# A change to a kernel

A Trainium2 kernel in raw Bass. Each change is traced through the code before it is run; then its result is given, and at the end why.

## The inputs

From the reference program:

~~~python
D_MODEL = 2048
BATCH = 1
SEQ = 256
DEPTH = 2
GRID_W = 64
CTX_LEN = 256
EPS = 1e-6
NA_HEADS = 16
NA_HEAD_DIM = 128
NA_WIDTH = NA_HEADS * NA_HEAD_DIM
NA_KH = 8
NA_KW = 16
SSD_HEAD_DIM = 64
SSD_WIDTH = D_MODEL
SSD_HEADS = SSD_WIDTH // SSD_HEAD_DIM
SSD_GROUPS = 8
SSD_HPG = SSD_HEADS // SSD_GROUPS
SSD_STATE = 128
SSD_CONV = 5
SSD_CHUNK = 128
SSD_XBC = SSD_WIDTH + 2 * SSD_GROUPS * SSD_STATE
SC_WIDTH = D_MODEL
SC_CONV = 3
MIX_WIDTH = NA_WIDTH + SSD_WIDTH
COL_Q = 0
COL_GATE_A = COL_Q + NA_WIDTH
COL_Z = COL_GATE_A + NA_WIDTH
COL_K = COL_Z + SSD_WIDTH
COL_V = COL_K + NA_WIDTH
COL_XBC = COL_V + NA_WIDTH
COL_DT = COL_XBC + SSD_XBC
EVEN_IN = COL_DT + 2 * SSD_HEADS
ODD_IN = 4 * SC_WIDTH
N_EVEN = (DEPTH + 1) // 2
N_ODD = DEPTH // 2
DEPTH_2 = 1
CHUNK = 64
Q_BLOCK = 128
HEAD_DIM = 128
D_MIX = D_MODEL
D_SB = D_MIX // 2
D_CH = D_MIX - D_SB
N_HEADS_SB = D_SB // HEAD_DIM
N_HEADS_CH = D_CH // HEAD_DIM
LEFT_CHUNKS = 8
BAND = LEFT_CHUNKS + 1
REL_CLIP = 256
def setup_inputs(seed=0):
    out = dict(first_inputs(seed))
    for name, value in second_inputs(seed + 1).items():
        if name != "x":
            out[name + "_2"] = value
    return out
def setup_inputs(seed=0):
    import zlib
    import numpy as np
    out = dict(_drawn_inputs(seed))
    spreads = {}
    factors = {'ctx': 2.874,
     'ssd_conv_b': 7.522,
     'ssd_d': 7.229,
     'ssd_norm_g': 4.451,
     'q_norm_g': 8.0,
     'k_norm_g': 8.0,
     'na_rpb': 8.0,
     'norm_g_2': 6.776,
     'q_norm_g_2': 8.0,
     'k_norm_g_2': 8.0,
     'rel_bias_2': 8.0}
    for name, (base, spread) in spreads.items():
        noise = np.random.default_rng([zlib.crc32(name.encode()), seed]).standard_normal(out[name].shape)
        drawn = base * np.exp(spread * noise) if base else spread * noise
        out[name] = jnp.asarray(drawn.astype(out[name].dtype))
    for name, factor in factors.items():
        out[name] = (out[name] * factor).astype(out[name].dtype)
    return out
~~~

## The kernel

This version passes the check below. Parts that the changes do not touch are left out, as marked.

~~~python
from contextlib import ExitStack
import concourse.bass as bass
import numpy as np
from concourse import mybir
F32 = mybir.dt.float32
ALU = mybir.AluOpType
ACT = mybir.ActivationFunctionType
AX = mybir.AxisListType
ds = bass.ds
P = 128
D = 2048
DC = D // P
# ... lines 13 to 17 left out
TILE = 256
SLOTS = 4
COL_Q, COL_GATE, COL_Z, COL_K, COL_V, COL_X = (n * D for n in range(6))
# ... lines 21 to 25 left out
RELN = 320
# ... lines 27 to 34 left out
COLUMN = {}
# ... lines 36 to 56 left out
def wait(eng, sem, value):
    if not (isinstance(value, int) and value <= 0):
        eng.wait_ge(sem, value)
class Chain:
    def __init__(self, eng, sem, base, steps):
        self.eng, self.sem, self.base, self.steps, self.n = eng, sem, base, steps, 0
    def link(self, ins):
        ins.then_inc(self.sem, 1)
        self.n += 1
# ... lines 66 to 75 stand in the diff
def program(nc, ctx, ins, out, scratch):
    def sb(name, *shape):
        return ctx.enter_context(nc.sbuf_tensor(name, [P, *shape], F32))
    def sem(name):
        return ctx.enter_context(nc.semaphore(name))
    w = [sb(f"w{s}", DC, TILE) for s in range(SLOTS)]
    cst = sb("cst", N_CONSTS)
    hT = sb("hT", DC, T + TC)
    xT = sb("xT", DC, T)
    yT = sb("yT", 2 * DC, T)
    cxT = yT[:, DC:2 * DC, :]
    colp = sb("colp", 4 * P)
    mod = sb("mod", 2, 48, 2)
    amp = sb("amp", 3, DC)
# ... lines 90 to 94 left out
    class Lay:
        def __init__(self, region, size):
            self.region, self.size, self.at = region, size, 0
        def __call__(self, *shape):
            n = int(np.prod(shape))
            v = self.region[:, self.at:self.at + n]
            self.at += n
            assert self.at <= self.size, self.at
# ... lines 103 to 106 left out
    bank = [ctx.enter_context(nc.psum_tensor(f"bank{i}", [P, 512], F32)) for i in range(6)]
# ... lines 108 to 111 left out
    def col(name, i=0):
        return colp[:, ds(COLUMN[name] + i, 1)]
    IDENT, ANTI, ONES, BIG_GE = const("ident"), const("anti"), const("ones"), const("big_ge")
    LE, GE, LT, GT = const("le"), const("ge"), const("lt"), const("gt")
    def chunk(t, c):
        return t[:, ds(c, 1), :].rearrange("p a b -> p (a b)")
    def both_diagonals(ap):
        return ap.rearrange("p (a b) -> p a b", a=4)[:, 0:4:3, :]
    L = Lay(work, WORK)
# ... lines 121 to 126 stand in the diff
    rsn = L(3, T + TC)
    graw, gexp, gsil = L(2, T), L(2, T), L(2, T)
    vtok = L(4, TILE)
    prob = L(2, T + TC)
    probT = L(4, T)
# ... lines 132 to 134 left out
    L = Lay(work, WORK)
# ... lines 136 to 152 left out
    L = Lay(w3, DC * TILE)
    wdt = L(DC, NDT)
    L.at = 0
# ... lines 156 to 159 left out
    L = Lay(work, WORK)
# ... lines 161 to 163 left out
    L = Lay(work, WORK)
# ... lines 165 to 183 left out
    PHASES = [("na", 8, 6, [1, 2, 4, 6]), ("ssd", 8, 6, [2, 4, 6, 6]), ("out", 4, 2, [1, 1, 2, 2]),
              ("sc", 8, 4, [1, 2, 3, 4]), ("sco", 2, 4, [1, 2, 3, 4]), ("sb", 4, 4, [1, 2, 3, 4]),
              ("ch", 4, 4, [1, 2, 3, 4]), ("out2", 2, 4, [1, 2, 3, 4])]
    ADA_IT = 6
    BANKS, GROUPS, EARLIER = {}, {}, {}
    b, g, before = 0, 2 * ADA_IT, None
    for ph in PHASES:
        BANKS[ph[0]], GROUPS[ph[0]], EARLIER[ph[0]] = b, g, before
        b, g, before = b + ph[1] * ph[2], g + ph[1], ph
# ... lines 193 to 199 stand in the diff
        sem(n) for n in ("cols_pe", "cols_dve", "c_exp", "c_silu", "ada_full", "mod_ready"))
    xt_pe, xt_dve = sem("xt_pe"), sem("xt_dve")
    norm_sq, norm_sum, norm_mm, norm_rs, norm_mul, norm_out = (
        sem(f"norm_{n}") for n in ("sq", "sum", "mm", "rs", "mul", "out"))
    act_link, dve_link, ssd_sq, ssd_ln, sb_e = (sem(n) for n in ("act_link", "dve_link", "ssd_sq", "ssd_ln", "sb_e"))
    def names(prefix, *which):
        return [sem(f"{prefix}_{n}") for n in which]
# ... lines 207 to 210 left out
    (s_conv, s_exp, s_silu, s_pads, s_xt, s_xtk, s_xe, s_cb, s_st, s_h, s_dd, s_ed, s_wm, s_yi, s_ys, s_t1, s_yz,
     s_rz, s_yn, s_ft, s_y) = names("ssd", "conv", "exp", "silu", "pads", "xt", "xtk", "xe", "cb", "st", "h", "dd",
                                    "ed", "wm", "yi", "ys", "t1", "yz", "rz", "yn", "ft", "y")
    sc_y = sem("sc_y")
# ... lines 215 to 222 left out
    def _(sp):
        sp.dma_start(cst[:, :], ins["consts"]).then_inc(consts_in, 16)
        def load(s, src):
            sp.dma_start(w[s][:, :, 0:src.shape[2]], src).then_inc(w_loaded[s], 16)
        def columns(i, start):
            return start + i * TILE if isinstance(i, int) else sp.snap(i * TILE + start)
        for s in range(SLOTS):
            load(s, w_ada[0][:, :, s * TILE:(s + 1) * TILE])
        for layer in range(2):
            with sp.Fori(1 - layer, ADA_IT) as i:
                for s in range(SLOTS):
                    at = sp.snap(i * (SLOTS * TILE) + s * TILE)
                    sp.wait_ge(ada_used, (i + layer * ADA_IT - 1) * SLOTS + s + 1)
                    load(s, w_ada[layer][:, :, ds(at, TILE)])
        def slot_free(phase, i, s):
            if isinstance(i, int) and i == 0:
                prev = EARLIER[phase]
                if prev is None:
                    return sp.wait_ge(ada_used, (2 * ADA_IT - 1) * SLOTS + s + 1)
                name, n, per, used = prev
                return sp.wait_ge(acc_full, BANKS[name] + (n - 1) * per + used[s])
            _, _, per, used = PHASE[phase]
            sp.wait_ge(acc_full, BANKS[phase] + (i - 1) * per + used[s])
        def na_biases(a):
            at = a * (2 * 465) if isinstance(a, int) else sp.snap(a * (2 * 465))
            wait(sp, na_sc, 4 * a)
            for h in range(2):
                for half in range(2):
                    src = bass.AP(ins["na_rpb"].tensor, at + h * 465 + (5 - (1 - half)) * 31 - 48,
                                  [[1, NA_COLS], [31, 6], [1, NA_COLS]])
                    sp.dma_start(hankel[half * 64:half * 64 + 64, h, :, :], src).then_inc(na_hk_in, 16)
        def na(i):
            at = [columns(i, c) for c in (COL_Q, COL_GATE, COL_K, COL_V)]
# ... lines 256 to 262 stand in the diff
            at = [columns(i, COL_X), columns(i, COL_Z)]
            half = [COL_B + i * P, COL_C + i * P] if isinstance(i, int) else [
                sp.snap(i * P + COL_B), sp.snap(i * P + COL_C)]
            slot_free("ssd", i, 0)
            load(0, w_in[:, :, ds(at[0], TILE)])
# ... lines 268 to 282 stand in the diff
                load(s, w_out[s % 2][:, :, ds(at[s // 2], TILE)])
        iterations(sp, 4, out_proj)
        def four(phase, src, starts, step, n):
            def body(i):
                at = [c + i * step if isinstance(i, int) else sp.snap(i * step + c) for c in starts]
# ... lines 288 to 294 stand in the diff
            at = a * (2 * RELN) if isinstance(a, int) else sp.snap(a * (2 * RELN))
            sp.wait_ge(ch_mask, 1)
            wait(sp, ch_sc, 4 * a)
            for h in range(2):
                for half, n in ((0, T), (1, T - 64)):
                    src = bass.AP(ins["rel_rev"].tensor, at + h * RELN + 1 + half * 64, [[1, 64], [1, n]])
                    sp.dma_start(hank2[half * 64:half * 64 + 64, h, 0:n], src).then_inc(ch_hk_in, 16)
        four("sc", w_sc, [n * D for n in range(4)], TILE, 8)
        four("sco", w_sco, [n * TILE for n in range(4)], 4 * TILE, 2)
        four("sb", w_in2, [n * 1024 for n in (0, 1, 3, 2)], TILE, 4)
        def ch(i):
            at = [4096 + n * 1024 + i * TILE if isinstance(i, int) else sp.snap(i * TILE + (4096 + n * 1024))
                  for n in (0, 1, 3, 2)]
# ... lines 308 to 314 stand in the diff
    @block.tensor
    def _(pe):
        def mm(dst, lhsT, rhs, start=True, stop=True, free=False):
            return nc.tensor.matmul(dst, lhsT, rhs, start=start, stop=stop, skip_group_check=free)
        def tr(dst, src, n=P):
            return nc.tensor.transpose(dst, src, IDENT[0:n, 0:n])
        def loaded(s, phase, i):
            g = GROUPS[phase]
            extra = 0
            if s == 1:
                extra = 16 * (i + 1) if phase == "ssd" else (16 * 8 if g > GROUPS["ssd"] else 0)
# ... lines 326 to 328 left out
        def accumulate(phase, n, i):
            k = BANKS[phase] + i * PHASE[phase][2] + n
            wait(pe, acc_free, k - 1)
            return bank[n % 2]
        def featured(dst, s, ch, width, ready=None):
            for kc in range(DC):
                if ready:
                    pe.wait_ge(norm_out, ready(kc))
                last = mm(dst, w[s][:, kc, ch * P:(ch + 1) * P], hT[:, kc, 0:width], kc == 0, kc == DC - 1)
            return last
        def tokened(dst, s, tb, width=TILE, weights=None):
            src = w[s] if weights is None else weights
            for kc in range(DC):
                last = mm(dst, hT[:, kc, tb * P:(tb + 1) * P], src[:, kc, 0:width], kc == 0, kc == DC - 1)
# ... lines 343 to 348 left out
        pe.wait_ge(x_in, 64)
        for kc in range(DC):
            if kc >= 3:
                pe.wait_ge(xt_dve, kc - 2)
            for tb in range(4):
                last = tr(bank[3 + kc % 3][:, tb * P:(tb + 1) * P], xrow[:, tb, kc * P:(kc + 1) * P])
            last.then_inc(xt_pe, 1)
# ... lines 356 to 369 stand in the diff
        norm_sums(0, T + TC)
        def na_scores(a, h):
            pe.wait_ge(na_kq, 3 * a + 3)
            pe.wait_ge(na_hk, a + 1)
            wait(pe, na_p, 4 * a + 2 * h)
# ... lines 375 to 385 left out
        def na_values(a, h):
            pe.wait_ge(na_pts, 2 * a + h + 1)
            pe.wait_ge(acc_free, BANKS["na"] + 6 * a + 6)
            wait(pe, na_y, 2 * a + h)
            for kb in range(4):
# ... lines 391 to 397 stand in the diff
            for ch in range(2):
                last = featured(dst[:, ch * T:(ch + 1) * T], 0, ch, T, (lambda kc: 2 * kc + 1) if first and ch == 0 else None)
            last.then_inc(acc_full, 1)
            if not first:
                na_scores(a, 0)
# ... lines 403 to 414 left out
            for ch in range(2):
                dst = accumulate("na", 2 + ch, i)
                if first:
                    pe.wait_ge(norm_out, 2 * DC)
# ... lines 419 to 433 left out
        iterations(pe, 8, na)
# ... lines 435 to 443 left out
        def sums_of_dt():
# ... lines 445 to 457 left out
            mm(o[:, 160:192], LT, bwd(2))
            mm(o[:, 224:256], LT, bwd(3), True, False)
            mm(o[:, 224:256], ONES, bwd(2), False, True).then_inc(d_cs, 1)
            pe.wait_ge(d_csout, 3)
            for tb in range(2):
# ... lines 463 to 469 stand in the diff
            featured(dst[:, :], 0, 0, T + TC).then_inc(acc_full, 1)
            if first:
                steps_of_dt()
            else:
                pe.wait_ge(s_xtk, g)
# ... lines 475 to 484 left out
                wait(pe, s_y, 2 * s)
                for d in range(2):
                    for jb in range(2):
                        last = mm(bank[3][:, d * TILE:(d + 1) * TILE], btk[:, jb, :], xe[:, d, jb, :], jb == 0, jb == 1)
                last.then_inc(s_st, 1)
# ... lines 490 to 499 stand in the diff
                tokened(dst[:, 0:TILE], 2, tb).then_inc(acc_full, 1)
            if not first:
                ssd_features(s)
            pe.wait_ge(s_silu, 4 * g + 3)
            if not first:
# ... lines 505 to 511 left out
        def ssd_apply(s):
            pe.wait_ge(s_h, s + 1)
            pe.wait_ge(s_xtk, s + 1)
            for ib, dst in enumerate((bank[5][:, :], wide[:, 0:512])):
                last = mm(dst, cmT[:, ib * P:(ib + 1) * P], hst)
            last.then_inc(s_ys, 1)
            wait(pe, s_yz, 1 * s)
            for r in range(4):
                pe.wait_ge(s_wm, 4 * s + r + 1)
                for ib in range(2):
                    o = ib * TILE + r * 64
                    for jb in range(2):
                        last = mm(bank[4][:, o:o + 64], wm[:, r % 2, jb * T + ib * P:jb * T + (ib + 1) * P],
                                  xtk[:, jb, r * 64:(r + 1) * 64], jb == 0, jb == 1)
                last.then_inc(s_yi, 1)
# ... lines 527 to 532 left out
        iterations(pe, 8, ssd)
# ... lines 534 to 544 left out
        ssd_apply(7)
        ssd_features(7)
        pe.wait_ge(s_y, 16)
        def out_proj(i):
            for cb in range(2):
# ... lines 550 to 552 left out
                for ch in range(2):
                    for k in range(2 * DC):
                        last = mm(dst[:, ch * T:(ch + 1) * T], w[2 * cb + k // DC][:, k % DC, ch * P:(ch + 1) * P],
                                  yT[:, k, :], k == 0, k == 2 * DC - 1)
                last.then_inc(acc_full, 1)
        iterations(pe, 4, out_proj)
        norm_sums(1, T)
        def sc(i):
            for s in range(SLOTS):
                loaded(s, "sc", i)
# ... lines 563 to 569 stand in the diff
        def out_short(phase, n):
            def body(i):
                for s in range(SLOTS):
                    loaded(s, phase, i)
                    dst = accumulate(phase, s, i)
                    for ch in range(2):
                        for kc in range(DC):
                            last = mm(dst[:, ch * T:(ch + 1) * T], w[s][:, kc, ch * P:(ch + 1) * P], yT[:, kc, :],
                                      kc == 0, kc == DC - 1)
                    last.then_inc(acc_full, 1)
                    if phase == "out2":
                        rows(4 * i + s - 1, s)
            iterations(pe, n, body)
# ... lines 583 to 589 left out
        def sb_weights(a, h):
# ... lines 591 to 598 left out
            mm(o[:, 0:P], IDENT, BIG_GE, False, False, True)
            mm(o[:, T:T + P], IDENT, BIG_GE, False, True, True).then_inc(sb_w, 1)
        def values2(phase, a, h, p_ready, src, po, y):
            pe.wait_ge(p_ready, 2 * a + h + 1)
            pe.wait_ge(acc_free, BANKS[phase] + 4 * a + 4)
            wait(pe, y, 2 * a + h)
# ... lines 605 to 611 stand in the diff
                                      lambda: (values2("sb", a, 0, sb_p, prob2, sb_po, sb_y), sb_weights(a, 1),
                                               values2("sb", a, 1, sb_p, prob2, sb_po, sb_y)))):
                project2("sb", s, i, first)
                if not first:
                    todo()
            values_of("sb", i)
        def project2(phase, n, i, first):
            dst = accumulate(phase, n, i)
            loaded(n, phase, i)
            for ch in range(2):
                last = featured(dst[:, ch * T:(ch + 1) * T], n, ch, T,
                                (lambda kc: 3 * DC + kc + 1) if first and phase == "sb" and n + ch == 0 else None)
            last.then_inc(acc_full, 1)
        def values_of(phase, i):
            dst = accumulate(phase, 3, i)
            loaded(3, phase, i)
# ... lines 628 to 630 left out
        iterations(pe, 4, sbreak)
# ... lines 632 to 644 left out
            mm(o[:, 0:T], ANTI, hank2[:, h, :], False, True).then_inc(ch_sc, 1)
        def ch_transposes(a, h):
            pe.wait_ge(ch_pn, 4 * a + 2 * h + 2)
            wait(pe, ch_pts, 2 * a + h)
            for n in range(3):
# ... lines 650 to 656 stand in the diff
                ch_scores(a, 0)
            project2("ch", 1, i, first)
            if not first:
                ch_transposes(a, 0)
                ch_scores(a, 1)
# ... lines 662 to 672 left out
        iterations(pe, 4, chband)
# ... lines 674 to 678 left out
        def rows(n, s):
            if isinstance(n, int) and n < 0:
                return
            pe.wait_ge(acc_free, BANKS["out2"] + n + 1)
# ... lines 683 to 688 left out
        out_short("out2", 2)
        rows(7, 0)
    @block.scalar
    def _(act):
# ... lines 693 to 704 left out
        for name, src in rows.items():
            at = COLUMN["sc_conv_w"] + 16 * int(name[2]) if name in ("sc0", "sc1", "sc2") else COLUMN[name]
            n = src.shape[0] // P
            act.dma_start(prm[at % P:at % P + n, at // P, :], src.rearrange("(a b) -> a b", b=P)).then_inc(params_in, 16)
            n_rows += 1
        assert n_rows == 21
        for src, at in ((ins["x"][0], 0), (ins["ctx"][0], 2)):
            for tb in range(2):
                act.dma_start(xrow[:, at + tb, :], src[tb * P:(tb + 1) * P, :]).then_inc(x_in, 16)
        act.wait_ge(cols_dve, 1)
        A(sil_e, colp[:, ds(COLUMN["c"], 32)], ACT.Exp, scale=-1.0).then_inc(c_exp, 1)
# ... lines 716 to 730 left out
        norm(0, (xT[:, :, :], cxT), lambda: act.wait_ge(xt_dve, DC))
        act.wait_ge(mod_ready, 2)
        for kc in range(DC):
            for k in range(2):
                act.wait_ge(norm_mul, 2 * kc + k + 1)
                v = hT[:, kc, k * T:(k + 1) * T]
                A(v, v, ACT.Identity, bias=mod[:, 0, kc, k:k + 1]).then_inc(norm_out, 1)
        def full(phase, n, i):
            act.wait_ge(acc_full, BANKS[phase] + i * PHASE[phase][2] + n + 1)
# ... lines 740 to 744 left out
                  accum_out=row_sum[:, qb:qb + 1]).then_inc(na_p, 1)
        def na_rms(i, n):
            act.wait_ge(na_ss, 3 * i + n + 1)
            wait(act, na_kq, 3 * i)
            A(rsn[:, n, :], bank[2][:, :], ACT.Ln, scale=1.0 / P, bias=EPS).then_inc(na_lnfree, 1)
# ... lines 750 to 756 stand in the diff
            full("na", 0, i)
            wait(act, na_kq, 3 * i)
            A(qraw.rearrange("p a b -> p (a b)"), bank[0][:, :], ACT.Copy)
            wait(act, na_ss, 3 * i)
            A(qsq.rearrange("p a b -> p (a b)"), bank[0][:, :], ACT.Square).then_inc(acc_free, 1)
# ... lines 762 to 780 left out
        iterations(act, 8, na)
# ... lines 782 to 807 left out
        def cs_rows(s):
            at = s * (4 * T) if isinstance(s, int) else act.snap(s * (4 * T))
            wait(act, s_dd, 4 * s)
            for d in range(2):
                src = bass.AP(scratch.tensor, at + d * 32 * T, [[0, P], [T, 4], [1, T]])
                act.dma_start(csb[:, d, :, :], src).then_inc(csb_in, 16)
# ... lines 814 to 820 stand in the diff
              ACT.Copy).then_inc(acc_free, 1)
        def conv_exp(g, n):
            act.wait_ge(s_conv, 4 * g + n + 1)
# ... lines 824 to 833 stand in the diff
                A(v, v, ACT.Exp).then_inc(s_ed, 1)
        def ssd_rms(s):
            act.wait_ge(s_yz, s + 1)
            for ib in range(2):
                A(zexp[:, ib, :], yz[:, ib, :], ACT.Square, accum_out=ssz[:, ib:ib + 1]).then_inc(ssd_sq, 1)
            act.wait_ge(ssd_sq, 2 * s + 2)
            A(rz, ssz, ACT.Ln, scale=1.0 / TILE, bias=EPS).then_inc(ssd_ln, 1)
# ... lines 841 to 861 stand in the diff
                A(zraw[:, tb, :], bank[tb][:, 0:TILE], ACT.Copy)
                A(zexp[:, tb, :], bank[tb][:, 0:TILE], ACT.Exp, scale=-1.0).then_inc(acc_free, 1)
            cs_rows(g)
# ... lines 865 to 870 stand in the diff
        norm(1, (xT[:, :, :],), out_done(BANKS["sc"]))
        for kc in range(DC):
            act.wait_ge(norm_mul, 2 * DC + kc + 1)
            v = hT[:, kc, 0:T]
            A(v, v, ACT.Identity, bias=mod[:, 1, kc, 0:1]).then_inc(norm_out, 1)
# ... lines 876 to 883 left out
        iterations(act, 8, sc)
# ... lines 885 to 895 left out
            act.wait_ge(sb_w, 2 * a + h + 1)
            wait(act, sb_po, 2 * a + h)
            A(prob2, bank[4][:, 0:3 * P], ACT.Exp, scale=-1.0).then_inc(sb_p, 1)
        def empty2(phase, n, i, dst, func=ACT.Copy, scale=1.0, last=True):
            r = A(dst.rearrange("p a b -> p (a b)"), bank[n % 2][:, :], func, scale=scale)
# ... lines 901 to 907 stand in the diff
            empty2("sb", 0, i, q2raw)
            if not first:
                sb_logs(a, 0)
            full("sb", 1, i)
            empty2("sb", 1, i, k2raw)
# ... lines 913 to 924 left out
        iterations(act, 4, sbreak)
# ... lines 926 to 928 left out
        sb_exp(3, 1)
        def ch_exp(a, h):
            wait(act, ch_pt, 2 * a + h)
            for qb, (lo, hi) in enumerate(((0, P), (P, 3 * P))):
                act.wait_ge(ch_max, 4 * a + 2 * h + qb + 1)
# ... lines 934 to 940 stand in the diff
            full("ch", 0, i)
            wait(act, ch_kq, 2 * i)
            empty2("ch", 0, i, q2raw, last=False)
            empty2("ch", 0, i, q2sq, ACT.Square)
            if not first:
# ... lines 946 to 963 left out
        iterations(act, 4, chband)
        for h in range(2):
            ch_exp(3, h)
        def rows_out(n):
            at = n * TILE if isinstance(n, int) else act.snap(n * TILE)
# ... lines 969 to 972 left out
            for tb in range(2):
                act.dma_start(out[0, tb * P:(tb + 1) * P, ds(at, TILE)], o_row[:, tb, :]).then_inc(o_out, 16)
        iterations(act, 8, rows_out)
        act.wait_ge(o_out, 32 * 8)
    @block.vector
    def _(dve):
        v = nc.vector
        total = [0]
        def link(ins_):
            total[0] += 1
# ... lines 983 to 995 stand in the diff
        dve.wait_ge(c_exp, 1)
        link(v.tensor_scalar(sil_e, sil_e, 1.0, None, ALU.add))
        link(v.reciprocal(sil_e, sil_e))
        v.tensor_tensor(sil, colp[:, ds(COLUMN["c"], 32)], sil_e, ALU.mult).then_inc(c_silu, 1)
        for kc in range(DC):
            dve.wait_ge(xt_pe, kc + 1)
            v.tensor_copy(xT[:, kc, :], bank[3 + kc % 3][:, 0:T])
            v.tensor_copy(cxT[:, kc, :], bank[3 + kc % 3][:, T:2 * T]).then_inc(xt_dve, 1)
# ... lines 1004 to 1012 stand in the diff
        dve.wait_ge(mod_ready, 2)
        for n, (layer, k) in enumerate(((0, 0), (0, 1), (1, 0))):
            scale = mod[:, layer, DC:2 * DC, k:k + 1].rearrange("p a b -> p (a b)")
            link(v.tensor_scalar(amp[:, n, :], scale, 1.0, None, ALU.add))
            link(v.tensor_tensor(amp[:, n, :], amp[:, n, :], colp[:, ds(COLUMN[f"norm_g{layer}"], DC)], ALU.mult))
        dve.wait_ge(norm_rs, 1)
        for kc in range(DC):
            for k, src in enumerate((xT, cxT)):
                v.scalar_tensor_tensor(out=hT[:, kc, k * T:(k + 1) * T], in0=src[:, kc, :], scalar=amp[:, k, kc:kc + 1],
# ... lines 1022 to 1042 left out
            link(v.tensor_scalar(exp_, exp_, 1.0, None, ALU.add))
            link(v.reciprocal(exp_, exp_))
            return v.tensor_tensor(out_, raw, exp_, ALU.mult)
        def na_biases(a):
            dve.wait_ge(na_hk_in, 64 * a + 64)
            f = hankel.rearrange("p a b c -> p (a b) c")
# ... lines 1049 to 1055 stand in the diff
                na_softmax(a, 1, link)
# ... lines 1057 to 1063 stand in the diff
            dve.wait_ge(acc_free, BANKS["na"] + 6 * i + 2)
            wait(dve, na_y, 2 * i)
            silu(flat(gsil), flat(graw), flat(gexp), link).then_inc(na_g, 1)
            for h in range(2):
                dve.wait_ge(na_rs, 3 * i + 2 + h)
                v.scalar_tensor_tensor(out=khat[:, h, :], in0=kraw[:, h, :], scalar=col("k_g"), in1=rsn[:, 1 + h, :],
# ... lines 1070 to 1079 left out
        def conv(g, n, link):
            c = (2 * g, 2 * g + 1, DC + g, DC + 8 + g)[n]
            dve.wait_ge(acc_free, BANKS["ssd"] + 6 * g + n + 1)
            seqs = 2 if n < 3 else 1
            o = acc[:, n % 2, 0:seqs * T].rearrange("p (a b) -> p a b", a=seqs)
            tap = lambda k: pad[:, n % 2, 0:seqs, k:k + T]
            link(v.tensor_scalar(o, tap(0), col("conv_w0", c), col("conv_b", c), ALU.mult, ALU.add))
            for k in range(1, 5):
                last = v.scalar_tensor_tensor(out=o, in0=tap(k), scalar=col(f"conv_w{k}", c), in1=o, op0=ALU.mult,
                                              op1=ALU.add)
                if k < 4:
                    link(last)
            last.then_inc(s_conv, 1)
# ... lines 1093 to 1113 left out
        def to_the_end(s):
            dve.wait_ge(s_xtk, s + 1)
            wait(dve, s_st, s)
            for d in range(2):
                decays = toend[:, :, ds(d * 32 + 4 * s, 4)].unsqueeze(3).broadcast_to([P, 2, 4, 64])
# ... lines 1119 to 1125 left out
        def decays(s, r):
# ... lines 1127 to 1129 left out
            at = lambda jb, d: cs[:, jb, ds(d * 32 + 4 * s + r, 1)]
            f, b = decay[:, r % 2, 0, :], decay[:, r % 2, 1, :]
            for dst, src, scalar in ((f[:, 0:T], csb[:, 0, r, :], at(0, 0)), (f[:, T:T + P], csb[:, 0, r, P:T], at(1, 0)),
                                     (b[:, 0:P], csb[:, 1, r, 0:P], at(0, 1)), (b[:, P:P + T], csb[:, 1, r, :], at(1, 1))):
                last = v.tensor_scalar(dst, src, scalar, 0.0, ALU.subtract, ALU.min)
            last.then_inc(s_dd, 1)
        def weights(s, r, link):
# ... lines 1137 to 1139 left out
            at = lambda jb, d: dt[:, jb, ds(d * 32 + 4 * s + r, 1)]
            f, b, o, cb = decay[:, r % 2, 0, :], decay[:, r % 2, 1, :], wm[:, r % 2, :], bank[2]
            blk = lambda n: slice(n * P, (n + 1) * P)
            for dst, src, scalar, c in (
                    (o[:, blk(0)], f[:, blk(0)], at(0, 0), cbf[:, 0, :]), (o[:, blk(1)], f[:, blk(1)], at(0, 0), cb[:, blk(1)]),
                    (o[:, blk(3)], f[:, blk(2)], at(1, 0), cbf[:, 1, :]), (wtmp[:, 0, :], b[:, blk(0)], at(0, 1), cbb[:, 0, :]),
                    (o[:, blk(2)], b[:, blk(1)], at(1, 1), cb[:, blk(2)]), (wtmp[:, 1, :], b[:, blk(2)], at(1, 1), cbb[:, 1, :])):
# ... lines 1147 to 1155 left out
        def combine(s, link):
            dve.wait_ge(s_ys, s + 1)
            for ib, src in enumerate((bank[5][:, :], wide[:, 0:512])):
                e = ecs[:, ib, :].rearrange("p (d r) -> p d r", d=2)[:, :, ds(4 * s, 4)].unsqueeze(3)
                v.tensor_tensor(heads_of(ysd[:, ib, :, :]), heads_of(src.rearrange("p (a b) -> p a b", a=2)),
                                e.broadcast_to([P, 2, 4, 64]), ALU.mult).then_inc(s_t1, 1)
            dve.wait_ge(s_t1, 2 * s + 2)
            link(v.tensor_tensor(yz, ysd[:, :, 0, :], ysd[:, :, 1, :], ALU.add))
            dve.wait_ge(s_yi, 4 * s + 4)
            link(v.tensor_tensor(flat(yz), flat(yz), bank[4][:, :], ALU.add))
            skip = dskip[:, ds(4 * s, 4)].unsqueeze(2).broadcast_to([P, 4, 64]).unsqueeze(1).broadcast_to([P, 2, 4, 64])
            link(v.tensor_tensor(heads_of(ysd[:, 0, :, :]), heads_of(xtk[:, 0:2, :]), skip, ALU.mult))
            link(v.tensor_tensor(yz, yz, ysd[:, 0, :, :], ALU.add))
            dve.wait_ge(acc_free, BANKS["ssd"] + 6 * s + 6)
            link(silu(flat(zexp), flat(zraw), flat(zexp), link))
            v.tensor_tensor(yz, yz, zexp, ALU.mult).then_inc(s_yz, 1)
            dve.wait_ge(s_rz, s + 1)
            for ib in range(2):
                v.tensor_scalar(yz[:, ib, :], yz[:, ib, :], rz[:, ib:ib + 1], None, ALU.mult).then_inc(s_yn, 1)
        def features(s):
            dve.wait_ge(s_ft, s + 1)
            for c in range(2):
# ... lines 1178 to 1202 stand in the diff
            v.tensor_copy(flat(btk), bank[5][:, 0:2 * P]).then_inc(s_xtk, 1)
        v.memset(pad, 0.0).then_inc(s_pads, 1)
        looped(8, 16 + 8 + 1 + 4 + 7, ssd)
        to_the_end(7)
        mask_cb(7, link)
        all_heads(7, link)
        combine(7, link)
        features(7)
        def add_out(phase, n, layer):
            per = PHASE[phase][2]
            def body(i, link):
                for b in range(per):
                    k = i * (2 * per) + 2 * b
                    dve.wait_ge(acc_full, BANKS[phase] + i * per + b + 1)
                    for ch in range(2):
                        gate = mod[:, layer, ds(2 * DC + k + ch, 1), 0:1].rearrange("p a b -> p (a b)")
                        last = v.scalar_tensor_tensor(out=chunk(xT, k + ch), in0=bank[b % 2][:, ch * T:(ch + 1) * T],
                                                      scalar=gate, in1=chunk(xT, k + ch), op0=ALU.mult, op1=ALU.add)
                    last.then_inc(acc_free, 1)
            looped(n, 0, body)
# ... lines 1223 to 1225 left out
        for kc in range(DC):
            v.scalar_tensor_tensor(out=hT[:, kc, 0:T], in0=xT[:, kc, :], scalar=amp[:, 2, kc:kc + 1], in1=rs[:, 0:T],
# ... lines 1228 to 1250 left out
        for kc in range(DC):
            v.scalar_tensor_tensor(out=hT[:, kc, 0:T], in0=xT[:, kc, :], scalar=col("norm_g_2", kc), in1=rs[:, 0:T],
# ... lines 1253 to 1257 left out
            link(v.scalar_tensor_tensor(out=stay, in0=bank[3][:, 0:3 * P], scalar=0.0, in1=zlog, op0=ALU.max, op1=ALU.add))
            diag = stay.rearrange("p (a b) -> p a b", a=3)[:, 0:3:2, :]
            v.tensor_tensor(diag, diag, LT.unsqueeze(1).broadcast_to([P, 2, P]), ALU.mult).then_inc(sb_stay, 1)
        def out2(a, h, po, y, base):
            dve.wait_ge(po, 2 * a + h + 1)
# ... lines 1263 to 1269 stand in the diff
                out2(a, 1, sb_po, sb_y, 0)
            dve.wait_ge(acc_free, BANKS["sb"] + 4 * i + 2)
            v.tensor_scalar(q2, q2raw, ATT, None, ALU.mult).then_inc(sb_kq, 1)
            v.tensor_copy(k2, k2raw)
            v.tensor_scalar(k2neg, k2raw, -1.0, None, ALU.mult).then_inc(sb_kq, 1)
# ... lines 1275 to 1278 left out
        for h in range(2):
            sb_stays(3, h, link)
            out2(3, h, sb_po, sb_y, 0)
# ... lines 1282 to 1292 left out
                link(v.reciprocal(rowinv2[:, qb:qb + 1], rowsum2[:, qb:qb + 1]))
                v.tensor_scalar(prob2[:, lo:hi], prob2[:, lo:hi], rowinv2[:, qb:qb + 1], None, ALU.mult).then_inc(ch_pn, 1)
        def ch_turned(a, h):
            dve.wait_ge(ch_pt, 2 * a + h + 1)
            wait(dve, ch_po, 2 * a + h)
# ... lines 1298 to 1304 stand in the diff
                out2(a, 0, ch_po, ch_y, 8)
                ch_turned(a, 1)
                out2(a, 1, ch_po, ch_y, 8)
            for n, (dst, src, g) in enumerate(((q2, q2raw, qg2), (k2, k2raw, col("k_g2")))):
                dve.wait_ge(ch_rs, 2 * i + n + 1)
# ... lines 1310 to 1314 left out
        for h in range(2):
            ch_softmax(3, h, link)
            ch_turned(3, h)
            out2(3, h, ch_po, ch_y, 8)
        dve.wait_ge(ch_y, 8)
        def last_out(i, link):
            for b in range(4):
                n = 4 * i + b
                dve.wait_ge(acc_full, BANKS["out2"] + n + 1)
# ... lines 1324 to 1347 left out
~~~

## The check

Each version is built for the chip and then run in the instruction-level simulator with its race detector on. The run must end, and the outputs must be finite and agree with the reference within bounds. A version can fail by a data race, a semaphore race, a deadlock, NaN or inf, wrong values, a read of memory that it has not written, or a refusal by the build. The simulator fills memory that was never written with NaN and refuses most reads of bytes that still belong to an earlier tile.

## Change 1, to the kernel above

~~~diff
--- before.py
+++ after.py
@@ -66,10 +66,14 @@
         self.eng.wait_ge(self.sem, self.base + self.n)
     def close(self):
         assert self.n == self.steps, f"{self.sem}: {self.n} links, not {self.steps}"
-def iterations(eng, n, body):
-    body(0)
-    with eng.Fori(1, n) as i:
+def iterations(eng, n, body, peeled=2):
+    for i in range(peeled):
         body(i)
+    if n > peeled:
+        with eng.Fori(peeled, n) as i:
+            body(i)
+def is_first(i):
+    return isinstance(i, int) and i == 0
 def build(nc, ins, out, scratch):
     with ExitStack() as ctx:
         program(nc, ctx, ins, out, scratch)
@@ -121,6 +125,7 @@
     prm = L(4, P)
     sil, sil_e = L(32), L(32)
     xrow = L(4, D)
+    arow = L(2, TILE)
     L = Lay(work, WORK)
     qraw, qsq, qhat = L(2, T), L(2, T), L(2, T)
     kraw, ksq, khat = L(2, T + TC), L(2, T + TC), L(2, T + TC)
@@ -193,7 +198,7 @@
     PHASE = {ph[0]: ph for ph in PHASES}
     acc_full, acc_free = sem("acc_full"), sem("acc_free")
     w_loaded = [sem(f"w_loaded{s}") for s in range(SLOTS)]
-    ada_used = sem("ada_used")
+    ada_used, ada_row, ada_turned = sem("ada_used"), sem("ada_row"), sem("ada_turned")
     consts_in, params_zeroed, params_in, x_in, ssd_in = (
         sem(n) for n in ("consts_in", "params_zeroed", "params_in", "x_in", "ssd_in"))
     cols_pe, cols_dve, c_exp, c_silu, ada_full, mod_ready = (
@@ -256,7 +261,7 @@
             for s in range(SLOTS):
                 slot_free("na", i, s)
                 load(s, w_in[:, :, ds(at[s], TILE)])
-                if s == 1 and not isinstance(i, int):
+                if s == 1 and not is_first(i):
                     na_biases(i - 1)
         iterations(sp, 8, na)
         def ssd(i):
@@ -268,15 +273,15 @@
             slot_free("ssd", i, 1)
             for n in range(2):
                 sp.dma_start(w[1][:, :, n * P:(n + 1) * P], w_in[:, :, ds(half[n], P)]).then_inc(w_loaded[1], 16)
-            if isinstance(i, int):
+            if is_first(i):
                 na_biases(7)
             slot_free("ssd", i, 2)
             load(2, w_in[:, :, ds(at[1], TILE)])
         iterations(sp, 8, ssd)
         def out_proj(i):
-            at = [sp.snap(i * (2 * TILE) + n * TILE) if not isinstance(i, int) else n * TILE for n in range(2)]
+            at = [sp.snap(i * (2 * TILE) + n * TILE) if not isinstance(i, int) else (2 * i + n) * TILE for n in range(2)]
             for s in range(SLOTS):
-                if isinstance(i, int) and s == 3:
+                if is_first(i) and s == 3:
                     sp.wait_ge(s_y, 16)
                 else:
                     slot_free("out", i, s)
@@ -288,7 +293,7 @@
                 for s in range(SLOTS):
                     slot_free(phase, i, s)
                     load(s, src[:, :, ds(at[s], TILE)])
-                    if phase == "out2" and s == 1 and isinstance(i, int):
+                    if phase == "out2" and s == 1 and is_first(i):
                         ch_biases(3)
             iterations(sp, n, body)
         def ch_biases(a):
@@ -308,7 +313,7 @@
             for s in range(SLOTS):
                 slot_free("ch", i, s)
                 load(s, w_in2[:, :, ds(at[s], TILE)])
-                if s == 1 and not isinstance(i, int):
+                if s == 1 and not is_first(i):
                     ch_biases(i - 1)
         iterations(sp, 4, ch)
         four("out2", w_out2, [n * TILE for n in range(4)], 4 * TILE, 2)
@@ -356,14 +361,24 @@
         pe.wait_ge(c_silu, 1)
         pair = sil.rearrange("p (a b) -> p b a", a=2)
         for layer in range(2):
-            with pe.Fori(0, ADA_IT) as i:
+            def ada(i, layer=layer):
+                t = i * SLOTS + layer * ADA_IT * SLOTS
+                def turn(s):
+                    pe.wait_ge(ada_row, t + s + 1)
+                    for ch in range(2):
+                        last = mm(bank[layer][:, ds(i * 16 + s * 4 + ch * 2, 2)], arow[0:2, s % 2, ch * P:(ch + 1) * P],
+                                  IDENT[0:2, 0:2])
+                    last.then_inc(ada_turned, 1)
                 for s in range(SLOTS):
                     pe.wait_ge(w_loaded[s], 16 * (i + layer * ADA_IT + 1))
-                    for ch in range(2):
-                        dst = bank[layer][:, ds(i * 16 + s * 4 + ch * 2, 2)]
-                        for kc in range(DC):
-                            last = mm(dst, w[s][:, kc, ch * P:(ch + 1) * P], pair[:, kc, :], kc == 0, kc == DC - 1)
+                    wait(pe, ada_row, t + s - 1)
+                    for kc in range(DC):
+                        last = mm(bank[3 + s % 2][0:2, 0:TILE], pair[:, kc, :], w[s][:, kc, :], kc == 0, kc == DC - 1)
                     last.then_inc(ada_used, 1)
+                    if s:
+                        turn(s - 1)
+                turn(SLOTS - 1)
+            iterations(pe, ADA_IT, ada, 1)
         def norm_sums(n, width):
             pe.wait_ge(norm_sum, n + 1)
             mm(bank[2][:, 0:width], ONES, ssq[:, 0:width]).then_inc(norm_mm, 1)
@@ -391,7 +406,7 @@
                 last = mm(bank[5][:, 0:T], vtok[:, kb, h * P:(h + 1) * P], probT[:, kb, :], kb == 0, kb == 3)
             last.then_inc(na_po, 1)
         def na(i):
-            first = isinstance(i, int)
+            first = is_first(i)
             a = i - 1
             loaded(0, "na", i)
             dst = accumulate("na", 0, i)
@@ -463,7 +478,7 @@
                 last = tr(bank[4][0:NDT, tb * P:(tb + 1) * P], cs[:, tb, :])
             last.then_inc(d_rows, 1)
         def ssd(g):
-            first = isinstance(g, int)
+            first = is_first(g)
             s = g - 1
             loaded(0, "ssd", g)
             dst = accumulate("ssd", 0, g)
@@ -490,10 +505,10 @@
             loaded(1, "ssd", g)
             dst = accumulate("ssd", 2, g)
             featured(dst[:, :], 1, 0, T + TC).then_inc(acc_full, 1)
+            if not first:
+                ssd_apply(s)
             dst = accumulate("ssd", 3, g)
             featured(dst[:, 0:T], 1, 1, T).then_inc(acc_full, 1)
-            if not first:
-                ssd_apply(s)
             loaded(2, "ssd", g)
             for tb in range(2):
                 dst = accumulate("ssd", 4 + tb, g)
@@ -563,7 +578,7 @@
                 dst = accumulate("sc", s, i)
                 for ch in range(2):
                     last = featured(dst[:, ch * T:(ch + 1) * T], s, ch, T,
-                                    (lambda kc: 2 * DC + kc + 1) if isinstance(i, int) and s + ch == 0 else None)
+                                    (lambda kc: 2 * DC + kc + 1) if is_first(i) and s + ch == 0 else None)
                 last.then_inc(acc_full, 1)
         iterations(pe, 8, sc)
         pe.wait_ge(sc_y, 16)
@@ -605,7 +620,7 @@
             mm(bank[5][:, 0:T], v2[:, 0, h * P:(h + 1) * P], src[:, 0:T], True, False)
             mm(bank[5][:, P:T], v2[:, 1, h * P:(h + 1) * P], src[:, T:T + P], False, True).then_inc(po, 1)
         def sbreak(i):
-            first = isinstance(i, int)
+            first = is_first(i)
             a = i - 1
             for s, todo in enumerate((lambda: sb_scores(a, 0),
                                       lambda: (sb_weights(a, 0), sb_scores(a, 1)),
@@ -650,7 +665,7 @@
                 last = tr(wide[:, n * P:(n + 1) * P], prob2[:, n * P:(n + 1) * P])
             last.then_inc(ch_pt, 1)
         def chband(i):
-            first = isinstance(i, int)
+            first = is_first(i)
             a = i - 1
             project2("ch", 0, i, first)
             if not first:
@@ -750,7 +765,7 @@
             act.wait_ge(na_lnfree, 3 * i + n + 1)
             A(rsn[:, n, :], rsn[:, n, :], ACT.Exp, scale=-0.5).then_inc(na_rs, 1)
         def na(i):
-            first = isinstance(i, int)
+            first = is_first(i)
             a = i - 1
             if first:
                 act.wait_ge(norm_out, 2 * DC)
@@ -814,7 +829,7 @@
         def conv_in(g, n):
             full("ssd", n, g)
             wait(act, s_conv, 4 * g + n - 1)
-            if isinstance(g, int):
+            if is_first(g):
                 act.wait_ge(s_pads, 1)
             seqs = 2 if n < 3 else 1
             A(pad[:, n % 2, 0:seqs, 2:T + 2], bank[n % 2][:, 0:seqs * T].rearrange("p (a b) -> p a b", a=seqs),
@@ -824,10 +839,11 @@
             wait(act, s_silu, 4 * g + n - 1)
             width = T + TC if n < 3 else T
             A(cexp[:, n % 2, 0:width], acc[:, n % 2, 0:width], ACT.Exp, scale=-1.0).then_inc(s_exp, 1)
-        def ssd_scan(s):
+        def ssd_states(s):
             act.wait_ge(s_st, s + 1)
             wait(act, s_ys, s)
             A(hst, bank[3][:, :], ACT.Copy).then_inc(s_h, 1)
+        def ssd_scan(s):
             for r in range(4):
                 act.wait_ge(s_dd, 4 * s + r + 1)
                 v = decay[:, r % 2, :, :]
@@ -841,21 +857,24 @@
             act.wait_ge(ssd_ln, s + 1)
             A(rz, rz, ACT.Exp, scale=-0.5).then_inc(s_rz, 1)
         def ssd(g):
-            first = isinstance(g, int)
+            first = is_first(g)
             conv_in(g, 0)
             if first:
                 ssd_dt()
+            else:
+                ssd_scan(g - 1)
             conv_in(g, 1)
             if not first:
-                ssd_scan(g - 1)
+                ssd_states(g - 1)
             conv_exp(g, 0)
             conv_exp(g, 1)
+            if not first:
+                ssd_rms(g - 1)
             conv_in(g, 2)
             conv_exp(g, 2)
             conv_in(g, 3)
             conv_exp(g, 3)
             if not first:
-                ssd_rms(g - 1)
                 act.wait_ge(s_yn, 2 * g)
             for tb in range(2):
                 full("ssd", 4 + tb, g)
@@ -865,6 +884,7 @@
         ssd_setup()
         iterations(act, 8, ssd)
         ssd_scan(7)
+        ssd_states(7)
         ssd_rms(7)
         def out_done(n):
             return lambda: act.wait_ge(acc_free, n)
@@ -901,7 +921,7 @@
             if last:
                 r.then_inc(acc_free, 1)
         def sbreak(i):
-            first = isinstance(i, int)
+            first = is_first(i)
             a = i - 1
             full("sb", 0, i)
             wait(act, sb_kq, 2 * i)
@@ -934,7 +954,7 @@
                 A(prob2[:, lo:hi], bank[3 + qb][:, 0:hi - lo], ACT.Exp, bias=negmax2[:, qb:qb + 1],
                   accum_out=rowsum2[:, qb:qb + 1]).then_inc(ch_p, 1)
         def chband(i):
-            first = isinstance(i, int)
+            first = is_first(i)
             a = i - 1
             if first:
                 act.wait_ge(sb_y, 8)
@@ -983,13 +1003,15 @@
             ins_.then_inc(dve_link, 1)
             dve.wait_ge(dve_link, total[0])
         def looped(n, steps, body):
-            body(0, link)
+            for i in range(2):
+                body(i, link)
             start = total[0]
-            with dve.Fori(1, n) as i:
-                chain = Chain(dve, dve_link, start + (i - 1) * steps, steps)
-                body(i, chain.link)
-                chain.close()
-            total[0] = start + (n - 1) * steps
+            if n > 2:
+                with dve.Fori(2, n) as i:
+                    chain = Chain(dve, dve_link, start + (i - 2) * steps, steps)
+                    body(i, chain.link)
+                    chain.close()
+                total[0] = start + (n - 2) * steps
         v.memset(prm, 0.0).then_inc(params_zeroed, 1)
         dve.wait_ge(cols_pe, 1)
         v.tensor_copy(colp[:, :], bank[2][:, :]).then_inc(cols_dve, 1)
@@ -1004,9 +1026,19 @@
         def norm_sum_squares(n, squares, width):
             dve.wait_ge(norm_sq, squares)
             v.tensor_reduce(ssq[:, 0:width], hT[:, :, 0:width].rearrange("p c t -> p t c"), AX.X, ALU.add).then_inc(norm_sum, 1)
+        def ada_rows(first):
+            def body(i):
+                for s in range(SLOTS):
+                    t = i * SLOTS + first + s
+                    dve.wait_ge(ada_used, t + 1)
+                    wait(dve, ada_turned, t - 1)
+                    v.tensor_copy(arow[0:2, s % 2, :], bank[3 + s % 2][0:2, 0:TILE]).then_inc(ada_row, 1)
+            return body
+        iterations(dve, ADA_IT, ada_rows(0), 1)
         norm_sum_squares(0, 2, T + TC)
+        iterations(dve, ADA_IT, ada_rows(ADA_IT * SLOTS), 1)
         for layer in range(2):
-            dve.wait_ge(ada_used, (layer + 1) * ADA_IT * SLOTS)
+            dve.wait_ge(ada_turned, (layer + 1) * ADA_IT * SLOTS)
             bias = colp[:, ds(COLUMN[f"ada_b{layer}"], 48)].unsqueeze(2).broadcast_to([P, 48, 2])
             v.tensor_tensor(mod[:, layer, :, :], bank[layer][:, 0:96].rearrange("p (a b) -> p a b", b=2), bias,
                             ALU.add).then_inc(mod_ready, 1)
@@ -1049,7 +1081,7 @@
             v.tensor_tensor(f, f, na_mask, ALU.add).then_inc(na_hk, 1)
         def na(i, link):
             a = i - 1
-            if not isinstance(i, int):
+            if not is_first(i):
                 na_biases(a)
                 na_softmax(a, 0, link)
                 na_turned(a, 0)
@@ -1057,7 +1089,7 @@
             dve.wait_ge(na_rs, 3 * i + 1)
             v.scalar_tensor_tensor(out=flat(qhat), in0=flat(qraw), scalar=qg, in1=rsn[:, 0, :], op0=ALU.mult,
                                    op1=ALU.mult).then_inc(na_kq, 1)
-            if not isinstance(i, int):
+            if not is_first(i):
                 na_out(a, 0)
                 na_turned(a, 1)
                 na_out(a, 1)
@@ -1178,25 +1210,25 @@
                 v.tensor_scalar(chunk(yT, DC + 2 * s + c), bank[3][:, c * T:(c + 1) * T], col("ssd_norm_g", 2 * s + c),
                                 None, ALU.mult).then_inc(s_y, 1)
         def ssd(g, link):
-            first = isinstance(g, int)
+            first = is_first(g)
             s = g - 1
             conv(g, 0, link)
             if first:
                 steps_of_dt()
             else:
                 to_the_end(s)
-            conv(g, 1, link)
-            if not first:
                 mask_cb(s, link)
                 all_heads(s, link)
+            conv(g, 1, link)
             conv_silu(g, 0, link)
             conv_silu(g, 1, link)
+            if not first:
+                combine(s, link)
             conv(g, 2, link)
             conv_silu(g, 2, link)
             conv(g, 3, link)
             conv_silu(g, 3, link)
             if not first:
-                combine(s, link)
                 features(s)
             dve.wait_ge(s_xt, g + 1)
             v.tensor_copy(flat(xtk), wide[:, :])
@@ -1263,7 +1295,7 @@
             v.tensor_tensor(chunk(yT, base + 2 * a + h), bank[5][:, 0:T], g2sil[:, h, :], ALU.mult).then_inc(y, 1)
         def sbreak(i, link):
             a = i - 1
-            if not isinstance(i, int):
+            if not is_first(i):
                 for h in range(2):
                     sb_stays(a, h, link)
                 out2(a, 0, sb_po, sb_y, 0)
@@ -1298,7 +1330,7 @@
             v.tensor_copy(prob2T, wide[:, 0:3 * P]).then_inc(ch_pts, 1)
         def chband(i, link):
             a = i - 1
-            if not isinstance(i, int):
+            if not is_first(i):
                 ch_softmax(a, 0, link)
                 ch_turned(a, 0)
                 ch_softmax(a, 1, link)
~~~

### Trace

1. The diff, in order.
   - `iterations` peels two trips and loops the rest; `is_first` is new.
   - `arow = L(2, TILE)` is new in the work region; the semaphores `ada_row` and `ada_turned` are new.
   - SP: the `is_first` tests, and `out_proj` columns for an integer `i`.
   - PE ada: `pair` becomes stationary and `w[s]` moving. The output goes to `bank[3 + s % 2][0:2, 0:TILE]`, then `turn` writes `bank[layer]`.
   - PE ssd: `ssd_apply(s)` moves ahead of accumulator 3.
   - ACT ssd: the scan is split into `ssd_scan` and `ssd_states`, and `ssd_scan` and `ssd_rms` move.
   - DVE: `looped` peels two; `ada_rows` copies `bank[3 + s % 2]` to `arow`; `mod` waits on `ada_turned`; `mask_cb`, `all_heads` and `combine` move earlier.

2. Peeling. With n = 8 the trips are 0, 1, then a loop 2..7. With n = 2 no loop is emitted. In `looped`, `start + (i - 2) * steps` gives start at i = 2, and the total afterwards is start + (n - 2) * steps. For n = 2 the total is what the two bodies added. Trip 1 now has integer indices: `slot_free` with i = 1 takes the second branch and waits for BANKS + used[s], as before. `columns`, `na_biases(0)`, `cs_rows` and `half` all take integers. In `out_proj`, `(2 * i + n) * TILE` at i = 1 gives 512 and 768, matching the snapped form. Peeling closes.

3. Chain count in ssd, 16 + 8 + 1 + 4 + 7 = 36: the reorder moves calls but removes none. Conv gives 4 × 4 and combine gives 1+1+1+1+2+1 = 7. It agrees.

4. Could the ssd reorder deadlock? Take trip g = 1, s = 0. ACT runs `conv_in(1, 0)` and then `ssd_scan(0)`, which needs `s_dd` up to 4. DVE supplies these in `all_heads`, whose body is left out. The `wm` double slot suggests that head 2's weights wait for `s_yi`, which needs PE `ssd_apply(0)`, which needs `s_h` from `ssd_states(0)`, behind the scan. Whether head 3's decays precede head 2's weights is in left-out lines. The order inside `all_heads` is unchanged, and in the old code too the scan was finished by ACT only after all four `s_dd`, but `s_h` then came before it. The printed lines cannot decide this; the two decay slots allow decays 3 to be issued after weights 1 only.

5. `ssd_apply` itself comes after accumulator 2, which needs `acc_free` from `conv_in(1, 0)` only. Accumulator 3 needs `conv_in(1, 1)`, which ACT does before `ssd_states`. `combine(0)` waits `s_ys`, `s_yi` 4 and `acc_free` of trip 0; `ssd_rms(0)` waits `s_yz` 1 and answers with `s_rz`. `conv_silu(1, 0)` and `(1, 1)` precede it and need `conv_exp`, which ACT issues before `ssd_rms`. No printed cycle. `zexp` is overwritten by the squares only after `s_yz`, and refilled only after `s_yn` reaches 2g. Those close.

6. Ada arithmetic. `mm(bank[3 + s % 2][0:2, 0:TILE], pair[:, kc, :], w[s][:, kc, :])` computes `pair.T @ w`, shape [2, 256] over K = 128, with 16 steps. The output is 1 KiB in one bank. `turn` has lhsT `arow[0:2, s % 2, ...]` (K = 2, M = 128) and rhs `IDENT[0:2, 0:2]`, giving [128, 2] at column i*16 + s*4 + ch*2. This is the old layout. Each turn starts a fresh group and finishes it, so clearing the bank's bits harms nothing, since the PSUM page of the Trainium skill says bits are cleared, not data.

7. Ada handshakes. Layer 0, i = 0: matmul s = 0 and s = 1 wait for `ada_row` at -1 and 0, skipped. s = 2 waits for 1, so bank 3 was copied. DVE row 2 waits `ada_used` 3 and `ada_turned` 1, so `arow` slot 0 has been read. Layer 1 starts at t = 24: s = 0 waits for `ada_row` 23, so bank 3's row 22 is out. The last trip of layer 1 ends with `turn(3)`, `ada_turned` 48, which `mod` waits for. `norm_sum_squares` between the layers depends on ACT squares that need `xt_dve`, already produced. No cycle. `arow` lies after `xrow` in the same layout, so they do not overlap.

8. Who used banks 3 and 4 before the first ada matmul? PE issues `last = tr(bank[3 + kc % 3]...)` for kc = 0..15, with `pe.wait_ge(xt_dve, kc - 2)`. kc = 13 lands in bank 4, kc = 14 in bank 5, kc = 15 in bank 3. The last wait is `xt_dve` 13, which says only that kc = 12 has been copied. Copies 13, 14 and 15 remain outstanding.

9. Does something between order them? After the transposes PE has `pe.wait_ge(c_silu, 1)`, then `w_loaded[0]` at 16, then `wait(pe, ada_row, t + s - 1)` with -1, which emits nothing. `c_silu` is incremented by the DVE `tensor_tensor` into `sil`, which stands before the loop of `v.tensor_copy(xT[:, kc, :], bank[3 + kc % 3][:, 0:T])`. `w_loaded` comes from an SP load that depends on no copy. So the s = 0 matmul may write `bank[3][0:2, 0:256]` while DVE still has to read `bank[3][:, 0:T]` for kc = 15. The s = 1 matmul may likewise hit bank 4 ahead of copy 13, since its wait value is 0.

10. Correction check on step 9: line numbers 349–355 are the transpose loop, and the hunk starts at 356 with the `c_silu` wait, so no unseen line sits between. Formerly the ada matmuls wrote banks 0 and 1, and did not need `xt_dve` 16. The PSUM page of the Trainium skill states that a TensorE write and a VectorE access to the same bank and quadrant need a semaphore, and these share partitions 0–31.

11. Weighing. The missing order on bank 3 is present on every schedule and comes very early, before any ssd phase. The open point of step 4 would only be met later. Forecast: the race detector reports the unordered PE write against the DVE read of bank 3 (or 4).

Verdict before the run: it fails with a data race (chance of passing: 4 in 100).

### Result

The version failed with a data race.

~~~text
PsumBankConflict: PSUM bank conflict (core 0): DVE READ(bank3) and the earlier PE WRITE(bank3) both use PSUM bank 3, partitions 0-31, and nothing orders them: the earlier instruction is PE instruction #69 and engine DVE is only synchronized with PE instructions through #68.
Prior Instruction I-685 :  PE Matmult wait:S[w_loaded0]>=16 out=[dt.float32@bank3_set:[[512, 2], [1, 256]]] in=[dt.float32@w0_set:[[4096, 128], [1, 256]], dt.float32@work_set+512:[[13300, 128], [16, 2]]] start_tensor_calc=True stop_tensor_calc=False tile_size=(128, 32) tile_position=(0, 0) 
Current Instruction I-6065 : DVE TensorCopy wait:S[xt_pe]>=16 out=[dt.float32@xT_set+3840:[[4096, 128], [1, 256]]] in=[dt.float32@bank3_set:[[512, 128], [1, 256]]] 
~~~

## Trying a fix

Steps 8 and 9 found this fault. PE Matmult I-685, waiting only for `w_loaded0` at 16, writes bank 3, partitions 0-31; DVE TensorCopy I-6065, waiting for `xt_pe` at 16, reads it. PE must wait for `xt_dve` at `DC`, once, which also covers copies 13 and 14 in banks 4 and 5.

~~~diff
--- before.py
+++ after.py
@@ -360,4 +360,5 @@
             last.then_inc(xt_pe, 1)
         pe.wait_ge(c_silu, 1)
+        pe.wait_ge(xt_dve, DC)
         pair = sil.rearrange("p (a b) -> p b a", a=2)
         for layer in range(2):
~~~

The count of 16 comes from the last `tensor_copy` out of the transpose banks, so every later ada matmul follows all those reads. DVE makes these copies before its first `ada_rows` wait, and they need only `xt_pe`, already issued, so no cycle arises. No space or link count changes. The remaining risk is the reordered ssd phase, whose `all_heads` body is left out and which this race hid; the printed waits there show no cycle. Chance of passing: 77 in 100.

The patched version passed the check.

The pass confirms that `pe.wait_ge(xt_dve, DC)` supplies the missing order and that no later fault was hidden from the check; the patched version was not run on a chip. The patch cures the fault and keeps the whole change. It gives up the overlap of the first modulation matmuls with the last copies. The wait could equally stand just before the first matmul into bank 3.

## Why change 1 failed

The rule is that a TensorE write and a VectorE read of one PSUM bank and quadrant need a semaphore between them; it comes from the PSUM page of the Trainium skill. Before the change these matmuls wrote `bank[layer]`, banks 0 and 1, clear of the copies. A chip is exposed too: the page says such a collision raises an error and spoils data, and an early write could put wrong values in partitions 0 and 1 of `xT`.

The trace in hindsight. The forecast of the trace was right, and steps 8 and 9 decided it. The bank 4 case in step 9 follows from the code, though the message does not name it; the added wait covers it. Step 4 rested on the left-out body of `all_heads`. The patched version keeps the reordered ssd phase and ran to its end, so the simulator found no deadlock there. Its pass likewise agrees with steps 2, 3, 5 and 7.

To carry over. When matmul output moves to PSUM banks that an earlier phase used, check that the first writes are ordered after that phase's last reads of those banks, by a wait of their own or through other waits: a ring's wait at its last trip leaves the final readers uncovered, and the new ring's first waits may be zero or below and emit nothing.
